# A change to a kernel

A Trainium2 kernel in Tile. Each change is traced through the code before it is run; then its result is given, and at the end why.

## The inputs

From the reference program:

~~~python
D_MODEL = 2048
BATCH = 1
SEQ = 256
DEPTH = 1
DEC_BATCH = 8
DEC_SEQ = 8
PAST_LEN = 2048
PAGE_SIZE = 128
MIX_WIDTH = D_MODEL
S5_WIDTH = MIX_WIDTH // 2
S5_GROUP = 16
S5_GROUPS = S5_WIDTH // S5_GROUP
S5_STATE = 64
RET_WIDTH = MIX_WIDTH - S5_WIDTH
RET_HEADS = 8
RET_HEAD_DIM = RET_WIDTH // RET_HEADS
RET_CHUNK = 128
ROPE_BASE = 10000.0
D_FF = ((8 * D_MODEL + 2) // 3 + 255) // 256 * 256
IN_WIDTH = S5_WIDTH + 4 * RET_WIDTH
NORM_EPS = 1e-6
kernel_name = "hybrid_s5_retention_decode_step"
_drawn_inputs = setup_inputs
def setup_inputs(seed: int = 0) -> dict:
    key = jax.random.key(seed)
    ks = jax.random.split(key, 24)
    nrm = jax.random.normal
    n_idx = jnp.arange(S5_STATE, dtype=jnp.float32)
    return {
        "x_prompt": nrm(ks[0], (BATCH, SEQ, D_MODEL), jnp.float32),
        "x_sample": nrm(ks[1], (DEC_BATCH, DEC_SEQ, D_MODEL), jnp.float32),
        "state_s5_re": 0.5 * nrm(ks[2], (DEPTH, DEC_BATCH, S5_GROUPS, S5_STATE), jnp.float32),
        "state_s5_im": 0.5 * nrm(ks[3], (DEPTH, DEC_BATCH, S5_GROUPS, S5_STATE), jnp.float32),
        "state_ret": 0.5 * nrm(ks[4], (DEPTH, DEC_BATCH, RET_HEADS, RET_HEAD_DIM, RET_HEAD_DIM), jnp.float32),
        "norm_mix": 1.0 + 0.02 * nrm(ks[5], (DEPTH, D_MODEL), jnp.float32),
        "w_in": nrm(ks[6], (DEPTH, D_MODEL, IN_WIDTH), jnp.float32) * D_MODEL ** -0.5,
        "s5_lambda_re": -0.5 + 0.01 * nrm(ks[7], (DEPTH, S5_GROUPS, S5_STATE), jnp.float32),
        "s5_lambda_im": math.pi * n_idx + 0.01 * nrm(ks[8], (DEPTH, S5_GROUPS, S5_STATE), jnp.float32),
        "s5_log_step": jax.random.uniform(ks[9], (DEPTH, S5_GROUPS), jnp.float32,
                                          minval=math.log(1e-3), maxval=math.log(1e-1)),
        "s5_b_re": nrm(ks[10], (DEPTH, S5_GROUPS, S5_STATE, S5_GROUP), jnp.float32) * (2 * S5_GROUP) ** -0.5,
        "s5_b_im": nrm(ks[11], (DEPTH, S5_GROUPS, S5_STATE, S5_GROUP), jnp.float32) * (2 * S5_GROUP) ** -0.5,
        "s5_c_re": 0.5 * nrm(ks[12], (DEPTH, S5_GROUPS, S5_GROUP, S5_STATE), jnp.float32),
        "s5_c_im": 0.5 * nrm(ks[13], (DEPTH, S5_GROUPS, S5_GROUP, S5_STATE), jnp.float32),
        "s5_d": nrm(ks[14], (DEPTH, S5_WIDTH), jnp.float32),
        "s5_w_glu": nrm(ks[15], (DEPTH, S5_WIDTH, S5_WIDTH), jnp.float32) * S5_WIDTH ** -0.5,
        "s5_b_glu": 0.02 * nrm(ks[16], (DEPTH, S5_WIDTH), jnp.float32),
        "ret_gn_w": 1.0 + 0.02 * nrm(ks[17], (DEPTH, RET_WIDTH), jnp.float32),
        "w_out": nrm(ks[18], (DEPTH, MIX_WIDTH, D_MODEL), jnp.float32) * MIX_WIDTH ** -0.5,
        "norm_ffn": 1.0 + 0.02 * nrm(ks[19], (DEPTH, D_MODEL), jnp.float32),
        "w_ffn_in": nrm(ks[20], (DEPTH, D_MODEL, 2 * D_FF), jnp.float32) * D_MODEL ** -0.5,
        "w_ffn_out": nrm(ks[21], (DEPTH, D_FF, D_MODEL), jnp.float32) * D_FF ** -0.5,
        "norm_final": 1.0 + 0.02 * nrm(ks[22], (D_MODEL,), jnp.float32),
    }
def setup_inputs(seed=0):
    import zlib
    import numpy as np
    out = dict(_drawn_inputs(seed))
    spreads = {}
    factors = {'s5_lambda_re': 18.931,
     's5_b_glu': 28.218,
     'ret_gn_w': 6.929,
     'norm_ffn': 4.316,
     'norm_final': 7.994}
    for name, (base, spread) in spreads.items():
        noise = np.random.default_rng([zlib.crc32(name.encode()), seed]).standard_normal(out[name].shape)
        drawn = base * np.exp(spread * noise) if base else spread * noise
        out[name] = __import__('jax').numpy.asarray(drawn.astype(out[name].dtype))
    for name, factor in factors.items():
        out[name] = (out[name] * factor).astype(out[name].dtype)
    return out
~~~

## The kernel

This version passes the check below. Parts that the changes do not touch are left out, as marked.

~~~python
import heapq
from contextlib import ExitStack
from math import factorial
import numpy as np
import concourse.bass as bass
import concourse.tile as tile
from concourse import mybir
from concourse._compat import with_exitstack
from concourse.masks import make_identity
F32 = mybir.dt.float32
F32R = mybir.dt.float32r
I32 = mybir.dt.int32
AF = mybir.ActivationFunctionType
ALU = mybir.AluOpType
ADD, SUB, MUL = ALU.add, ALU.subtract, ALU.mult
PSUM = bass.MemoryType.PSUM
P = 128
D = 2048
KT = D // P
NP, NB, NS = 256, 8, 8
N = NP + NB * NS
H = 8
DF = 5632
FT = DF // P
FCH = 4
FCT = FT // FCH
EPS = 1e-6
LPAST = 2048
CH = 4
NCP = NP // CH
NC = N // CH
TAIL = ((0, 1), (1, 2), (2, 3), (3, 5), (5, 8), (8, 11))
NPAIR = 32
MAGIC = 12582912.0
WP2 = (4, 3, 3)
PI_PARTS = (3.140625, 9.67502593994140625e-4, 1.509957990978376432e-7)
LN2_PARTS = (0.693359375, -2.12194440e-4)
@with_exitstack
def hybrid_kernel(ctx, tc, xT, w_in, w_out, w_glu, w_fi, w_fo, vecs, s5p, bc, x0,
                  r0, trig, masks, kdec, bmask, gq,
                  yT, s5p_o, s5s_o, rp_o, rs_o):
    nc = tc.nc
    pe, act, dve, pool, sp = nc.tensor, nc.scalar, nc.vector, nc.gpsimd, nc.sync
    cst = ctx.enter_context(tc.tile_pool(name="cst", bufs=1))
    wp = ctx.enter_context(tc.tile_pool(name="wp", bufs=1))
    ps_acc = ctx.enter_context(tc.tile_pool(name="ps_acc", bufs=2, space=PSUM))
    def f(t):
        return t.bitcast(F32)
    ident = cst.tile([P, P], F32, name="ident")
    make_identity(nc, ident)
    ones = cst.tile([P, P], F32, name="ones")
    pool.memset(ones, 1.0)
    vec = cst.tile([P, vecs.shape[1]], F32, name="vec")
    bmk = cst.tile([P, 4], F32, name="bmk")
    kv = cst.tile([P, H, P], F32, name="kv")
# ... lines 56 to 60 left out
    def v(nm, i):
        return vec[:, voff[nm] + i:voff[nm] + i + 1]
# ... lines 63 to 68 left out
    def spawn(gen, delay=0.0):
        clk.n += 1
        heapq.heappush(clk.heap, (clk.now + delay, clk.n, gen))
    def run_due(flush=False):
        while clk.heap and (flush or clk.heap[0][0] <= clk.now):
            t, _, gen = heapq.heappop(clk.heap)
            clk.now = max(clk.now, t)
            try:
                d = next(gen)
            except StopIteration:
                continue
            spawn(gen, d)
    def mm(cost, *a, **k):
        pe.matmul(*a, **k)
        clk.now += cost
    def tr(out, in_):
        m = in_.shape[0]
        pe.transpose(out, in_, ident[:m, :m])
        clk.now += 0.12
    onesr = ones.bitcast(F32R)
    def keep_warm(n):
        pt = ps_acc.tile([P, 512], F32, name="warm_ps", tag="acc", bufs=2)
        for _ in range(n):
            pe.matmul(pt, onesr, onesr.unsqueeze(1).to_broadcast([P, 4, P]), start=True, stop=True)
    wpool = [wp, (3, 3, 3)]
    def wload(src, nk, offset=3000):
        out = []
        with tc.high_priority(offset=offset):
            for k0 in range(0, nk, 8):
                m = min(8, nk - k0)
                raw, hi, lo = (wpool[0].tile([P, 8, P], d, name=n, tag=n, bufs=wpool[1][i])
                               for i, (n, d) in enumerate((("raw", F32), ("hi", F32R), ("lo", F32R))))
                sp.dma_start(raw[:, :m], src[:, k0:k0 + m])
                act.copy(hi[:, :m], raw[:, :m])
                dve.tensor_tensor(lo[:, :m], raw[:, :m], f(hi[:, :m]), SUB)
                out += [(hi[:, i], lo[:, i]) for i in range(m)]
        return out
    def gemm(name, src, nk, xhi, xlo, ps=None, ws=None):
        ws = ws or wload(src, nk)
        if ps is None:
            pt = ps_acc.tile([P, 512], F32, name=name, tag="acc", bufs=2)
            ps = pt[:, :N]
        for k, (hi, lo) in enumerate(ws):
            pe.matmul(ps, hi, xhi[:, k], start=k == 0, stop=False)
            pe.matmul(ps, hi, xlo[:, k], start=False, stop=False)
# ... lines 114 to 118 left out
    def gemm_late(name, src, n0, ks, nk, xhi, xlo):
        ws = [wload(src(n0 + i), nk) for i in range(2)]
        pss = []
        for k0, k1 in ((0, ks), (ks, nk)):
            for i in range(2):
                if not k0:
                    pss.append(ps_acc.tile([P, 512], F32, name=name, tag="acc", bufs=2)[:, :N])
# ... lines 126 to 134 left out
    def ts(out, a, s1, o1, s2=None, o2=None):
        if o2 is None:
            dve.tensor_scalar(out, a, s1, None, o1)
        else:
            dve.tensor_scalar(out, a, s1, s2, o1, o2)
        return out
    def tt(out, a, b, op):
        dve.tensor_tensor(out, a, b, op)
        return out
    def stt(out, a, s, b, o1, o2):
        dve.scalar_tensor_tensor(out, a, s, b, o1, o2)
        return out
    def rsqrt(t, y, tmp):
        ts(y.bitcast(I32), t.bitcast(I32), -0.5, MUL, float(0x1EF759DF), ADD)
        for _ in range(3):
            tt(tmp, y, y, MUL)
            tt(tmp, tmp, t, MUL)
            stt(y, tmp, 1.5, y, ADD, MUL)
    STARTS = (0, 128, 192)
    def rstd_bcast(pool_, acc, ps_of, tag, last=None, dl=5.0, ytok=None):
        def sums(a, name):
            ps = ps_of(name)
            for i, s in enumerate(STARTS):
                mm(0.1, ps[:, i:i + 1], a[:, s:s + P], ones[:, 0:1], start=True, stop=True)
            return ps[:, 0:3]
        ms = pool_.tile([P, 3], F32, name="ms", tag=tag + "ms")
        y = pool_.tile([P, 3], F32, name="ry", tag=tag + "ry")
        if ytok is not None:
            ytok.append(y)
        tmp = pool_.tile([P, 3], F32, name="rt", tag=tag + "rt")
# ... lines 165 to 168 left out
            ts(ms, ps, -0.5 / D, MUL, -0.5 * EPS, ADD)
            if last is not None:
                stt(ms, sums(last(), "ps_l"), -0.5 / D, ms, MUL, ADD)
            if last is not None:
                keep_warm(9)
            rsqrt(ms, y, tmp)
        yield dl
        ps2 = ps_of("ps_r2")
        for i, s in enumerate(STARTS):
            mm(0.22, ps2[:, s:s + P], y[:, i:i + 1].to_broadcast([P, P]), ident, start=True,
               stop=True)
        yield ps2[:, :N]
    retpool = ctx.enter_context(ExitStack())
    s5stack = ExitStack()
    xgstack = ExitStack()
    xg = xgstack.enter_context(tc.tile_pool(name="xg", bufs=1))
    mp = retpool.enter_context(tc.tile_pool(name="mp", bufs=1, side="right"))
    ps_m = retpool.enter_context(tc.tile_pool(name="ps_m", bufs=2, space=PSUM))
    ps_v = retpool.enter_context(tc.tile_pool(name="ps_v", bufs=1, space=PSUM))
    up = retpool.enter_context(tc.tile_pool(name="up", bufs=1, side="right"))
    s5 = s5stack.enter_context(tc.tile_pool(name="s5", bufs=1, side="right"))
    ps_b = s5stack.enter_context(tc.tile_pool(name="ps_b", bufs=1, space=PSUM))
    ps_y = s5stack.enter_context(tc.tile_pool(name="ps_y", bufs=1, space=PSUM))
    def misc(name):
        return ps_m.tile([P, 512], F32, name=name, tag="misc", bufs=2)
    xhi = xg.tile([P, KT, N], F32R, name="xhi")
    xlo = xg.tile([P, KT, N], F32R, name="xlo")
    rbc = mp.tile([P, N], F32, name="rbc")
    rtok = mp.tile([P, 3], F32, name="rtok")
    csr = mp.tile([P, 2, N], F32, name="csr")
    kdc = mp.tile([P, H, 3], F32, name="kdc")
    gqt = mp.tile([P, H, NS], F32, name="gqt")
    retp = mp.tile([P, H, N], F32, name="retp")
    qgs = [mp.tile([P, NB, 32], F32, name=f"qg{i}") for i in range(2)]
    for i in range(2):
        pool.memset(qgs[i], 0.0)
    smp = mp.tile([P, NB, 32], F32, name="smp")
    pool.memset(smp, 0.0)
    u32 = up.tile([P, 8, N], F32, name="u32")
    xrs = [u32[:, 0:4], u32[:, 4:8], retp[:, 0:4], retp[:, 4:8]]
    last_ins = {}
    def split_x(c, i0, i1):
        xr = xrs[c]
        for i in range(i0, i1):
            k = 4 * c + i
            if k == 0 or c == 3 and i % 2:
                ts(xhi[:, k], xr[:, i], v("g_mix", k), MUL)
            else:
                a_ = act.mul(xhi[:, k], xr[:, i], v("g_mix", k))
                last_ins["act"] = a_
            last_ins["dve"] = dve.scalar_tensor_tensor(xlo[:, k], xr[:, i], v("g_mix", k), f(xhi[:, k]), MUL, SUB)
    def square_x():
        for xr in xrs:
            act.activation(xr, xr, AF.Square)
        a = retp[:, 0:4]
        tt(a, a, retp[:, 4:8], ADD)
        tt(u32[:, 0:4], u32[:, 0:4], u32[:, 4:8], ADD)
        tt(a, a, u32[:, 0:4], ADD)
        tt(a[:, 0:2], a[:, 0:2], a[:, 2:4], ADD)
        tt(a[:, 0], a[:, 0], a[:, 1], ADD)
        return a[:, 0]
    NE = 8
    prm = s5.tile([P, 3, NPAIR], F32, name="prm")
    x0t = s5.tile([P, 2, NPAIR, NB], F32, name="x0t")
    tab = s5.tile([P, 2, NPAIR, NCP], F32, name="tab", tag="tab", bufs=1)
    rr = s5.tile([P, NPAIR], F32, name="rr")
    r4 = s5.tile([P, NPAIR], F32, name="r4")
    ff = s5.tile([P, 2, NPAIR], F32, name="ff")
    lp = s5.tile([P, 2, CH, NPAIR], F32, name="lp")
    gp = s5.tile([P, 2, CH - 1, NPAIR], F32, name="gp")
    lpc = s5.tile([P, 8, 2, 8, CH], F32, name="lpc")
    gpc = s5.tile([P, 8, 2, 8, CH], F32, name="gpc")
    ecs = s5.tile([P, 2 * NE, NPAIR], F32, name="ecs")
    lx0 = s5.tile([P, 2, NPAIR, NB], F32, name="lx0")
    endp = s5.tile([P, 2, NPAIR], F32, name="endp")
    ends = s5.tile([P, 2, 2, NPAIR, NB], F32, name="ends")
    d0s = [s5.tile([P, 2, 4, NCP], F32, name=f"d0{i}") for i in range(2)]
    xps = [s5.tile([P, 2, 4, NC], F32, name=f"xp{i}") for i in range(2)]
    cls_ = [s5.tile([P, 2, 4, CH + 1, 32], F32, name=f"cl{i}") for i in range(2)]
    bl = s5.tile([P, 8, CH, 32], F32, name="bl")
    kbd = s5.tile([P, CH, P], F32, name="kbd")
    for t_ in (*d0s, *xps, bl, kbd):
        pool.memset(t_, 0.0)
    scr = [None, 0]
    def newscr(i):
        scr[0] = cls_[i].rearrange("p r j t h -> p (r j t h)")
        scr[1] = 0
    def T(shape):
        n = int(np.prod(shape[1:]))
        a = scr[0][:, scr[1]:scr[1] + n]
        scr[1] += n
        if len(shape) == 3:
            a = a.rearrange("p (a b) -> p a b", b=shape[2])
        return a
    def vexp(out, x, shape):
        xc = ts(T(shape), x, -87.0, ALU.max, 88.0, ALU.min)
        n = ts(T(shape), xc, 1.4426950408889634, MUL, MAGIC, ADD)
        n = ts(n, n, MAGIC, SUB)
        r = stt(T(shape), n, -LN2_PARTS[0], xc, MUL, ADD)
        r = stt(r, n, -LN2_PARTS[1], r, MUL, ADD)
        q = T(shape)
        ts(q, r, 1.0 / 5040, MUL, 1.0 / 720, ADD)
        for cf in (1 / 120, 1 / 24, 1 / 6, 0.5, 1.0, 1.0):
# ... lines 272 to 281 left out
    def s5_step():
        newscr(0)
        dt_ = T(sh)
        vexp(dt_, prm[:, 2], sh)
        return dt_
    def s5_params(dt_):
# ... lines 288 to 291 left out
        nn = ts(T(she), ang, float(1 / np.pi), MUL, MAGIC, ADD)
        ts(nn, nn, MAGIC, SUB)
        for part in PI_PARTS:
            stt(ang, nn, -part, ang, MUL, ADD)
        par = ts(T(she), nn, 0.5, MUL, MAGIC, ADD)
        ts(par, par, MAGIC, SUB)
        stt(par, nn, 0.5, par, MUL, SUB)
        tt(par, par, par, MUL)
        ts(par, par, -8.0, MUL, 1.0, ADD)
# ... lines 301 to 304 left out
        for kk in (9, 7, 5, 3, 1):
            tt(q, q, a2, MUL)
            ts(q, q, (1.0 if (kk // 2) % 2 == 0 else -1.0) / factorial(kk), ADD)
        tt(q, q, ang, MUL)
        tt(es[:, 0::3], q, par, MUL)
        q = T(she)
        ts(q, a2, -1.0 / factorial(14), MUL, 1.0 / factorial(12), ADD)
        for kk in (10, 8, 6, 4, 2, 0):
            tt(q, q, a2, MUL)
            ts(q, q, (1.0 if (kk // 2) % 2 == 0 else -1.0) / factorial(kk), ADD)
        tt(ec[:, 0::3], q, par, MUL)
        for l in range(2):
# ... lines 317 to 320 left out
            tt(u2, s_, s_, MUL)
            tt(ec[:, l + 1::3][:, :n], u1, u2, SUB)
            stt(es[:, l + 1::3][:, :n], c_, 2.0, s_, MUL, MUL)
        for g in range(4):
            if g == 0:
                for _ in s5_tables(ec, es, g):
                    pass
            else:
                spawn(s5_tables(ec, es, g), max(0.0, T0 - 40.0 + 2 * PER * g - clk.now))
        newscr(1)
# ... lines 331 to 345 left out
        t4 = tt(T(sh), nr, prm[:, 1], MUL)
        tt(t3, t3, t4, SUB)
        tt(ff[:, 1], t3, rden, MUL)
        r2 = tt(T(sh), rr, rr, MUL)
        tt(r4, r2, r2, MUL)
        def cmul(o, a, b, shape):
            u1, u2 = T(shape), T(shape)
            tt(u1, a[0], b[0], MUL)
            tt(u2, a[1], b[1], MUL)
            tt(o[0], u1, u2, SUB)
            tt(u1, a[0], b[1], MUL)
            tt(u2, a[1], b[0], MUL)
            tt(o[1], u1, u2, ADD)
        def ri(t, i):
            return (t[:, 0, i], t[:, 1, i])
        def rep_(t, n):
            return tuple(t[:, q].unsqueeze(1).to_broadcast([P, n, NPAIR]) for q in range(2))
        cmul(ri(lp, 1), ri(lp, 0), ri(lp, 0), sh)
        cmul(ri(lp, slice(2, 4)), rep_(lp[:, :, 1], 2), ri(lp, slice(0, 2)), [P, 2, NPAIR])
        cmul(ri(gp, slice(0, 3)), rep_(ff, 3), ri(lp, slice(0, 3)), [P, 3, NPAIR])
        newscr(0)
        def b8(a):
            return a.unsqueeze(2).to_broadcast(shx)
        cmul((lx0[:, 0], lx0[:, 1]), (x0t[:, 0], x0t[:, 1]), (b8(lp[:, 0, 3]), b8(lp[:, 1, 3])), shx)
        for t_ in cls_:
            pool.memset(t_, 0.0)
        for q in range(2):
            for d in range(2):
                o = lpc[:, :, q, 4 * d:4 * d + 4]
                act.mul(o, lp[:, q].rearrange("p e (c j) -> p c j e", j=4), -1.0 if d > q else 1.0)
                o = gpc[:, :, q, 4 * d:4 * d + 4]
                act.copy(o[:, :, :, 0], ff[:, q].rearrange("p (c j) -> p c j", j=4))
                act.copy(o[:, :, :, 1:], gp[:, q].rearrange("p e (c j) -> p c j e", j=4))
    def s5_tables(ec, es, g):
        js = slice(8 * g, 8 * g + 8)
        pool.memset(tab[:, 0, js, 0:1], 1.0)
        pool.memset(tab[:, 1, js, 0:1], 0.0)
        m, lev = 1, 2
        while m < NCP:
            shm = [P, 8, m]
            er = ec[:, lev, js].unsqueeze(2)
            ei = es[:, lev, js].unsqueeze(2)
            c0, s0 = tab[:, 0, js, 0:m], tab[:, 1, js, 0:m]
            c1, s1 = tab[:, 0, js, m:2 * m], tab[:, 1, js, m:2 * m]
            if m == 1:
                pool.tensor_copy(c1, er)
                pool.tensor_copy(s1, ei)
            else:
                er, ei = er.to_broadcast(shm), ei.to_broadcast(shm)
                ta = s5.tile([P, 8, 32], F32, name="ta", tag="ta", bufs=1)[:, :, :m]
                pool.tensor_tensor(c1, c0, er, MUL)
                pool.tensor_tensor(ta, s0, ei, MUL)
                pool.tensor_tensor(c1, c1, ta, SUB)
                pool.tensor_tensor(ta, s0, er, MUL)
                pool.tensor_tensor(s1, c0, ei, MUL)
                pool.tensor_tensor(s1, s1, ta, ADD)
            m *= 2
            lev += 1
            yield 2.0 if g else 0.0
    s5_state = {}
    raws = {}
    def load_bc(c):
        if c < 8:
            raws[c] = s5.tile([P, 2, 8, 16], F32, name="raw_bc", tag="raw_bc", bufs=3)
            sp.dma_start(raws[c], bc[:, c])
    def s5_chunk(c):
        load_bc(c + 2)
        js = slice(4 * c, 4 * c + 4)
        cl, xp, d0 = cls_[c % 2], xps[c % 2], d0s[c % 2]
        up_ = s5.tile([P, CH, NC], F32, name="up_", tag="up_", bufs=2)
        act.copy(up_, u32[:, c].rearrange("p (c s) -> p s c", s=CH))
        kst = s5.tile([P, 4, NC], F32, name="kst", tag="kst", bufs=1)
        for j in range(4):
            for e in range(CH):
                sp.dma_start(kst[32 * e:32 * e + 32, j], up_[32 * j:32 * j + 32, CH - 1 - e])
        raw = raws[c]
        for q in range(2):
            for g in range(2):
                act.mul(cl[64 * g:64 * g + 64, q, :, 0, 16 * g:16 * g + 16],
                        raw[64 * g:64 * g + 64, 1, 4 * q:4 * q + 4], 1.0 - 2.0 * q)
        act.copy(d0[:, :, :, 1:], r4[:, js].unsqueeze(1).unsqueeze(3).to_broadcast([P, 2, 4, NCP - 1]))
        shm = [P, 8, CH, 16]
        for w_, pc in ((0, gpc), (1, lpc)):
            m1, m2 = (s5.tile(shm, F32, name=f"m{q}", tag=f"m{q}", bufs=1) for q in range(2))
            b_ = raw[:, w_].unsqueeze(2).to_broadcast(shm)
            tt(m1, b_, pc[:, c, 0].unsqueeze(3).to_broadcast(shm), MUL)
            tt(m2, b_, pc[:, c, 1].unsqueeze(3).to_broadcast(shm), MUL)
            for g in range(2):
                ps_, hs = slice(64 * g, 64 * g + 64), slice(16 * g, 16 * g + 16)
                if w_ == 0:
                    tt(bl[ps_, 0:4, :, hs], m1[ps_, 0:4], m2[ps_, 4:8], SUB)
                    tt(bl[ps_, 4:8, :, hs], m1[ps_, 4:8], m2[ps_, 0:4], ADD)
                else:
                    tt(cl[ps_, 0, :, 1:, hs], m1[ps_, 0:4], m2[ps_, 4:8], SUB)
                    tt(cl[ps_, 1, :, 1:, hs], m1[ps_, 4:8], m2[ps_, 0:4], SUB)
        yield DL["b1"]
        bst = s5.tile([P, 8, P], F32, name="bst", tag="bst", bufs=1)
        for q in range(2):
            pt = misc("pt")
            for i in range(4):
                tr(pt[:, P * i:P * i + P], bl[:, 4 * q + i].rearrange("p e h -> p (e h)"))
            pv = pt.rearrange("p (i s) -> p i s", s=P)
            act.copy(bst[:, 4 * q:4 * q + 4], pv)
        yield DL["k1"]
        pk_ = misc("pk_")
        for q in range(2):
            for j in range(4):
                mm(0.05, pk_[32 * j:32 * j + 32, 0:P], bl[:, 4 * q + j, 0],
                   cl[:, q, j, 0:CH].rearrange("p t h -> p (t h)"), start=q == 0, stop=q == 1,
                   tile_position=(0, 32 * j))
        for j in range(4):
            r = slice(32 * j, 32 * j + 32)
            act.copy(kbd[r, :, r], pk_[r, 0:P].rearrange("p (d h) -> p d h", h=32))
        yield DL["b2"]
        pb = ps_b.tile([P, 2, 512], F32, name="pb", tag="pb", bufs=1)
        for q in range(2):
            for j in range(4):
                o = pb[:, q, NC * j:NC * j + NC]
                i = 4 * q + j
                mm(0.2, o, bst[:, i], kst[:, j], start=True, stop=True)
        pv = pb[:, :, 0:4 * NC].rearrange("p r (j t) -> p r j t", t=NC)
        shr = [P, 2, 4, NCP]
        tb = [tab[:, q, js].unsqueeze(1).to_broadcast(shr) for q in range(2)]
        t = [s5.tile(shr, F32, name=f"t{q}", tag=f"m{q}", bufs=1) for q in range(2)]
        w = s5.tile(shr, F32, name="w", tag="w", bufs=1)
        for q in range(2):
            tt(t[q], pv[:, :, :, 0:NCP], tb[q], MUL)
        psm = pv[:, :, :, NCP:].rearrange("p r j (b q) -> p r j b q", q=2)
        for r in range(2):
            tt(ends[:, 0, r, js], psm[:, r, :, :, 0], lx0[:, r, js], ADD)
            act.copy(ends[:, 1, r, js], psm[:, r, :, :, 1])
        tt(w[:, 0], t[0][:, 0], t[1][:, 1], ADD)
        tt(w[:, 1], t[0][:, 1], t[1][:, 0], SUB)
        wf = w.rearrange("p r j t -> p (r j t)")
        dve.tensor_tensor_scan(wf, d0.rearrange("p r j t -> p (r j t)"), wf, 0.0, MUL, ADD)
        act.copy(endp[:, :, js], w[:, :, :, NCP - 1])
        t = [s5.tile(shr, F32, name=f"v{q}", tag=f"m{q}", bufs=1) for q in range(2)]
        for q in range(2):
            tt(t[q], w, tb[q], MUL)
        tt(xp[:, 0, :, 1:NCP], t[0][:, 0, :, 0:NCP - 1], t[1][:, 1, :, 0:NCP - 1], SUB)
        tt(xp[:, 1, :, 1:NCP], t[0][:, 1, :, 0:NCP - 1], t[1][:, 0, :, 0:NCP - 1], ADD)
        xs = xp[:, :, :, NCP:].rearrange("p r j (b q) -> p r j b q", q=2)
        for r in range(2):
            act.copy(xs[:, r, :, :, 0], x0t[:, r, js])
            act.copy(xs[:, r, :, :, 1], ends[:, 0, r, js])
        yield DL["scan"]
        py = ps_y.tile([P, 512], F32, name="py", tag="y", bufs=1)
        for d in range(CH):
            mm(0.47 * (CH - d) / CH + 0.07, py[:, NC * d:N], kbd[:, d],
               up_[:, 0:CH - d].rearrange("p s c -> p (s c)"), start=d == 0, stop=False)
        yield DL["x"]
        for t in range(CH):
            for q in range(2):
                for j in range(4):
                    r = 32 * j
                    mm(0.04, py[r:r + 32, NC * t:NC * t + NC], cl[:, q, j, t + 1], xp[:, q, j],
                       start=False, stop=t == CH - 1 and q == 1, tile_position=(0, r))
        y1 = s5.tile([P, N], F32, name="y1", tag="up_", bufs=2)
        y2 = s5.tile([P, N], F32, name="y2", tag="kst", bufs=1)
        stt(y1.rearrange("p (c s) -> p c s", s=CH), u32[:, c].rearrange("p (c s) -> p c s", s=CH),
            v("d", c), py[:, 0:N].rearrange("p (s c) -> p c s", c=NC), MUL, ADD)
        act.activation(y2, y1, AF.Square)
        act.activation(y2, y2, AF.Identity, scale=0.044715, bias=ones[:, 0:1])
# ... lines 509 to 511 left out
        if c == 7:
            s5_state["done"] = True
    EVAC = 1500
    GN = 1000
    GAM = [1.0 - 2.0 ** (-5.0 - h) for h in range(H)]
    rot_t = {}
    def rot(ps, name):
        assert rot_t["ready"]
        with tc.high_priority(offset=EVAC):
            return rot_(ps, name)
    def rot_(ps, name):
        sw = mp.tile([P, N], F32, name="sw", tag="sw", bufs=1)
        act.copy(sw[0:64], ps[64:128])
        act.copy(sw[64:128], ps[0:64])
        a = mp.tile([P, N], F32, name=name, tag=name, bufs=1)
        tt(a, ps, csr[:, 0], MUL)
        tt(sw, sw, csr[:, 1], MUL)
        tt(a, a, sw, ADD)
        return a
    def head_k(h, q_, qg, k_, R):
        yield DL["k"]
        pst = misc("pst")
        for i, s in enumerate(STARTS):
            tr(pst[:, P * i:P * i + P], k_[:, s:s + P])
        kd = mp.tile([P, 2, P], F32, name="kd", tag="kd", bufs=1)
        for i in range(2):
            act.mul(kd[:, i], pst[:, P * i:P * i + P], kdc[:, h, i:i + 1])
        act.mul(kv[64:128, h], pst[64:128, 2 * P:3 * P], kdc[64:128, h, 2:3])
        pss = misc("pss")
        mm(0.43, pss[:, 0:256], k_[:, 0:P], q_[:, 0:256], start=True, stop=True)
        mm(0.22, pss[:, 256:384], k_[:, P:256], q_[:, P:256], start=True, stop=True)
        mm(0.22, pss[:, 384:448], k_[:, 192:320], q_[:, 256:320], start=True, stop=True)
        sm = mp.tile([P, 384], F32, name="sm", tag="sm", bufs=1)
        mk = R["mk"]
# ... lines 546 to 550 left out
    def head_v(h, v_, qg, rt, R):
        yield DL["v"]
        pst2 = misc("pst2")
        for i, s in enumerate(STARTS):
            tr(pst2[:, P * i:P * i + P], v_[:, s:s + P])
        vT = mp.tile([P, 3, P], F32, name="vT", tag="vT", bufs=1)
        for i in range(3):
            act.mul(vT[:, i], pst2[:, P * i:P * i + P], rtok[:, i:i + 1])
        act.copy(kv[0:64, h], vT[64:128, 2])
        yield DL["o"]
        kd, sm = R["kd"], R["sm"]
        po = ps_v.tile([P, 4, P], F32, name="po", tag="po", bufs=1)
        mm(0.22, po[:, 0], sm[:, 0:P], vT[:, 0], start=True, stop=True)
        mm(0.22, po[:, 1], sm[:, P:256], vT[:, 0], start=True, stop=False)
        mm(0.22, po[:, 1], sm[:, 256:384], vT[:, 1], start=False, stop=True)
        for g in range(2):
            mm(0.22, po[:, 2 + g], smp[:, 4 * g:4 * g + 4].rearrange("p b t -> p (b t)"), vT[:, 2],
               start=g == 0, stop=False, skip_group_check=True)
        for g in range(2):
            for j in range(4):
                mm(0.06, po[32 * j:32 * j + 32, 2 + g], qg[:, 4 * g + j], rt[:, 4 * g + j], start=False,
                   stop=True, tile_position=(0, 32 * j), skip_group_check=True)
        st = mp.tile([P, 4, 6], F32, name="st", tag="st", bufs=1)
        mv = mp.tile([P, 2, 4], F32, name="mv", tag="mv", bufs=1)
        y = mp.tile([P, 2, 4], F32, name="gy", tag="gy", bufs=1)
# ... lines 576 to 582 left out
        on = mp.tile([P, 4, P], F32, name="on", tag="on", bufs=1)
        for i in range(4):
            act.activation(on[:, i], po[:, i], AF.Identity, scale=y[:, 0, i:i + 1],
                           bias=y[:, 1, i:i + 1])
        psr = misc("psr")
        mm(0.22, psr[:, :P], kd[:, 0], vT[:, 0], start=True, stop=False)
        mm(0.22, psr[:, :P], kd[:, 1], vT[:, 1], start=False, stop=True)
        rp = mp.tile([P, P], F32, name="rp", tag="rp", bufs=1)
        act.copy(rp, psr[:, :P])
        sp.dma_start(rp_o[h], rp)
        yield DL["c"]
        pn = misc("pn")
        for i in range(4):
            tr(pn[:, P * i:P * i + P], on[:, i])
        pairs_ = ((pn[:, 0:NP], retp[:, h, 0:NP], slice(0, NP)),
                  (pn[:, NP:].rearrange("p (b t) -> p b t", t=32)[:, :, 0:NS],
                   retp[:, h, NP:].rearrange("p (b t) -> p b t", t=NS), slice(NP, N)))
        sg = R.get("sgt")
        for i_, o, sl in pairs_:
            if sg is None:
                act.mul(o, i_, v("gn", h))
            else:
                g_ = sg[:, sl]
                if sl.start:
                    g_ = g_.rearrange("p (b t) -> p b t", t=NS)
                stt(o, i_, v("gn", h), g_, MUL, MUL)
        R["gn"] = True
        if sg is not None:
            R["sg"] = True
    def proj(i):
        return gemm("ps_p", w_in[i], KT, xhi, xlo)
    HS = [{} for _ in range(H)]
    def dense_u(c):
        ps = proj(c)
        return ps
    def do_u(c):
        ps = proj(c)
        with tc.high_priority(offset=EVAC):
            tt(u32[:, c], ps, rbc, MUL)
        run_due()
    def do_q(h, ps=None):
        ps = proj(8 + 4 * h) if ps is None else ps
        R = HS[h]
        rt = mp.tile([P, NB, P], F32, name="rt", tag="rt", bufs=1)
        sp.dma_start(rt, r0[h])
        mk = mp.tile([P, 320], F32, name="mk", tag="mk", bufs=2)
        sp.dma_start(mk, masks[h])
        R["mk"] = mk
        q_ = rot(ps, "q_")
# ... lines 632 to 636 left out
    def do_k(h, ps=None):
        ps = proj(9 + 4 * h) if ps is None else ps
        R = HS[h]
        k_ = rot(ps, "k_")
        spawn(head_k(h, R["q_"], R["qg"], k_, R))
        run_due()
    def do_v(h, ps=None):
        ps = proj(10 + 4 * h) if ps is None else ps
        R = HS[h]
        v_ = mp.tile([P, N], F32, name="v_", tag="v_", bufs=1)
        with tc.high_priority(offset=EVAC):
            act.copy(v_, ps)
        spawn(head_v(h, v_, R["qg"], R["rt"], R))
        run_due()
    def sg_mul(h, sg):
        while "gn" not in HS[h]:
            yield 1.0
        if "sg" in HS[h]:
            return
        with tc.high_priority(offset=EVAC):
            tt(retp[:, h], retp[:, h], sg, MUL)
        HS[h]["sg"] = True
    def do_g(h):
        ps = proj(11 + 4 * h)
        sg = mp.tile([P, N], F32, name="sg", tag="sg", bufs=2)
        with tc.high_priority(offset=EVAC):
            tt(sg, ps, rbc, MUL)
        act.activation(sg, sg, AF.Silu)
        HS[h]["sgt"] = sg
        spawn(sg_mul(h, sg))
        run_due()
    DL = dict(b1=14.2, k1=2.2, b2=4.6, scan=15.6, x=2.2, k=5.5, v=6.1,
              o=2.2, u=6.0, c=10.0, n2=1.6, n2b=2.4, nm=7.8)
    T0, PER = 52.6, 34.0
    clk.now = 8.0
    ctx.enter_context(tc.manual_schedule(engines={mybir.EngineType.PE, mybir.EngineType.Pool}))
    warm = cst.tile([P, 1], F32, name="warm")
    act.activation(warm, ones[:, 0:1], AF.Silu)
    ws = [[], []]
    with tc.high_priority(offset=100000):
        with tc.manual_schedule(engines={mybir.EngineType.SP}):
            act.dma_start(vec, vecs)
            k0 = 0
            for b, k1 in enumerate((2, 4, 8, 12, 16)):
                c, q = k0 // 4, slice(k0 % 8, (k1 - 1) % 8 + 1)
                for i in range(2):
                    if k0 % 8 == 0:
                        raw = (wp.tile([P, 8, P], F32, name="raw", tag="raw", bufs=wpool[1][0]) if not c else
                               s5.tile([P, 8, P], F32, name="raw0", tag="bst", bufs=1) if not i else
                               mp.tile([P, 8, P], F32, name="raw1", tag="rt", bufs=1))
                        ws[i].append([raw] + [wp.tile([P, 8, P], F32R, name=n, tag=n, bufs=wpool[1][1])
                                              for n in ("hi", "lo")])
                xs = [slice(0, 1), slice(1, 2)] if not b else [slice(k0 % 4, (k1 - 1) % 4 + 1)]
                for i in range(2):
                    if i < len(xs):
                        sp.dma_start(xrs[c][:, xs[i]], xT[:, 4 * c + xs[i].start:4 * c + xs[i].stop])
                    sp.dma_start(ws[i][-1][0][:, q], w_in[i, :, k0:k1])
                if b == 2:
                    sp.dma_start(prm, s5p)
                for i in range(2):
                    raw, hi, lo = ws[i][-1]
                    if i < len(xs):
                        split_x(c, xs[i].start, xs[i].stop)
                    act.copy(hi[:, q], raw[:, q])
                    last_ins["lo"] = dve.tensor_tensor(lo[:, q], raw[:, q], f(hi[:, q]), SUB)
                k0 = k1
    with tc.issue_after(last_ins["lo"].ins):
        dt_ = s5_step()
    py0 = ps_y.tile([P, 512], F32, name="py0", tag="y", bufs=1)
    pb0 = ps_b.tile([P, 2, 512], F32, name="pb0", tag="pb", bufs=1)
    ps0, ps1 = py0[:, :N], pb0[:, 0, :N]
    keep_warm(8)
    for k0, k1 in ((0, 2), (2, 4), (4, 8), (8, 12), (12, 16)):
        for i, ps in enumerate((ps0, ps1)):
            for k in range(k0, k1):
                hi, lo = (t_[:, k % 8] for t_ in ws[i][k // 8][1:])
                pe.matmul(ps, hi, xhi[:, k], start=k == 0, stop=False)
                pe.matmul(ps, hi, xlo[:, k], start=False, stop=False)
                pe.matmul(ps, lo, xhi[:, k], start=False, stop=k == KT - 1)
                clk.now += 0.4
    with tc.issue_after(last_ins["act"].ins), tc.issue_after(last_ins["dve"].ins):
        accq = square_x()
    for t_, s_ in ((x0t, x0), (csr, trig), (kdc, kdec),
                   (bmk, bmask), (gqt, gq)):
        sp.dma_start(t_, s_)
    for c in range(2):
        load_bc(c)
    s5_params(dt_)
    ytok = []
    rg = rstd_bcast(s5, accq, misc, "n1", ytok=ytok)
    def finish_norm():
        next(rg)
        act.copy(rtok, ytok[0])
        yield 4.5
        rps = next(rg)
        with tc.high_priority(offset=EVAC):
            act.copy(rbc, rps)
            tt(csr[:, 0], csr[:, 0], rbc, MUL)
            tt(csr[:, 1], csr[:, 1], rbc, MUL)
        tt(u32[:, 0], ps0, rbc, MUL)
        tt(u32[:, 1], ps1, rbc, MUL)
        rot_t["ready"] = True
    spawn(finish_norm(), DL["nm"])
    def start_chunk(c):
        def g():
            yield 0.0
            yield from s5_chunk(c)
        spawn(g(), max(0.0, T0 + PER * c - clk.now))
# ... lines 745 to 747 left out
    pk = proj(9)
    pv = gemm("ps_p", w_in[10], KT, xhi, xlo, ps=misc("ps_pv")[:, :N])
    do_q(0, pq)
    do_k(0, pk)
    do_v(0, pv)
    for h in range(H):
        if h:
# ... lines 755 to 765 left out
    xp = ctx.enter_context(tc.tile_pool(name="xp", bufs=1, reuse_waits="tile"))
    x1 = xp.tile([P, KT, N], F32, name="x1")
    for c in range(4):
        sp.dma_start(x1[:, 4 * c:4 * c + 4], xT[:, 4 * c:4 * c + 4])
    def advance():
        clk.now = max(clk.now, clk.heap[0][0])
        run_due()
    while "done" not in s5_state:
        advance()
    def fin(out, src, m, shape):
        u1, u2 = T(shape), T(shape)
        tt(u1, src[0], m[0], MUL)
        tt(u2, src[1], m[1], MUL)
        tt(out[:, 0], u1, u2, SUB)
        tt(u1, src[0], m[1], MUL)
        tt(u2, src[1], m[0], MUL)
        tt(out[:, 1], u1, u2, ADD)
    newscr(1)
    finp = s5.tile([P, 2, NPAIR], F32, name="finp", tag="m0", bufs=1)
    fins = s5.tile([P, 2, NPAIR, NB], F32, name="fins", tag="m1", bufs=1)
    fin(finp.unsqueeze(3), [endp[:, r].unsqueeze(2) for r in range(2)],
        [tab[:, r, :, NCP - 1:] for r in range(2)], [P, NPAIR, 1])
    fin(fins, [ends[:, 0, r] for r in range(2)],
        [lp[:, r, CH - 1].unsqueeze(2).to_broadcast(shx) for r in range(2)], shx)
    tt(fins, fins, ends[:, 1], ADD)
    sp.dma_start(s5p_o, finp)
    sp.dma_start(s5s_o, fins)
    class Cols:
        def __init__(self):
            self.a = []
        def __getitem__(self, i):
            return self.a[i[1]]
    rhi, rlo = Cols(), Cols()
    def split_r(t_, h):
        with tc.high_priority(offset=EVAC):
            act.copy(t_[:, 0], retp[:, h])
            tt(t_[:, 1], retp[:, h], f(t_[:, 0]), SUB)
        rhi.a.append(t_[:, 0])
        rlo.a.append(t_[:, 1])
    r4a = s5.tile([P, 4, 2, N], F32R, name="r4a", tag="tab", bufs=1)
    for h in range(4):
# ... lines 807 to 810 left out
    rpl = rpool.enter_context(tc.tile_pool(name="rpl", bufs=1, reuse_waits="tile"))
    r4b = rpl.tile([P, 4, 2, N], F32R, name="r4b")
# ... lines 813 to 816 left out
    while clk.heap:
        advance()
    s5stack.close()
    gl = ExitStack()
    glp = gl.enter_context(tc.tile_pool(name="glp", bufs=1, side="right", reuse_waits="tile"))
    yhi = glp.tile([P, 8, N], F32R, name="yhi")
    ylo = glp.tile([P, 8, N], F32R, name="ylo")
    for c in range(8):
        act.mul(yhi[:, c], u32[:, c], 0.5)
        stt(ylo[:, c], u32[:, c], 0.5, f(yhi[:, c]), MUL, SUB)
    for n in range(KT):
        if n == 0:
            late = gemm_late("ps_o", lambda n: w_out[n, :, 8:16], 0, 4, 8, rhi, rlo)
        ps = late[n] if n < 2 else gemm("ps_o", w_out[n, :, 8:16], 8, rhi, rlo)
        tt(x1[:, n], x1[:, n], ps, ADD)
    rpool.close()
    zhi = glp.tile([P, 8, N], F32R, name="zhi")
    zlo = glp.tile([P, 8, N], F32R, name="zlo")
    for n in range(8):
        ps = gemm("ps_g", w_glu[n], 8, yhi, ylo)
        sg = glp.tile([P, N], F32, name="sgl", tag="sgl", bufs=2)
# ... lines 838 to 841 left out
    hp = ctx.enter_context(tc.tile_pool(name="hp", bufs=1, reuse_waits="tile"))
    hhi = hp.tile([P, KT, N], F32R, name="hhi")
    hlo = hp.tile([P, KT, N], F32R, name="hlo")
    acc2 = hp.tile([P, N], F32, name="acc2")
    rbc2 = hp.tile([P, N], F32, name="rbc2")
    def square(n, pl):
        s = pl.tile([P, N], F32, name="sqx", tag="sqx", bufs=2)
        act.activation(s, x1[:, n], AF.Square)
        return s
# ... lines 851 to 864 left out
    fp = ctx.enter_context(tc.tile_pool(name="fp", bufs=1, side="right", reuse_waits="tile"))
    ps_n = ctx.enter_context(tc.tile_pool(name="ps_n", bufs=2, space=PSUM))
    def norm_ps(name):
        return ps_n.tile([P, 512], F32, name=name, tag="n", bufs=2)
    def ffn_norm():
        rg = rstd_bcast(hp, acc2, norm_ps, "n2")
        next(rg)
        yield DL["n2b"]
        act.copy(rbc2, next(rg))
    SU = {}
    def states_split():
        kvh, kvl = (wp.tile([P, 8, P], F32R, name=n, tag=n, bufs=3) for n in ("hi", "lo"))
        act.copy(kvh, kv)
        tt(kvl, kv, f(kvh), SUB)
        SU["k"] = [wp.tile([P, 8, P], F32R, name="hi", tag="hi", bufs=3) for _ in range(2)]
        SU["v"] = [wp.tile([P, 8, P], F32R, name="lo", tag="lo", bufs=3) for _ in range(2)]
        for i in range(2):
            for a in range(4):
                d = slice(32 * a, 32 * a + 32)
                sp.dma_start(f(SU["k"][i][d]), f((kvh, kvl)[a // 2][64 + 32 * i:96 + 32 * i]))
                sp.dma_start(f(SU["v"][i][d]), f((kvh, kvl)[a % 2][32 * i:32 * i + 32]))
    def states_load(h):
        rt = wp.tile([P, NB, P], F32, name="raw", tag="raw", bufs=3)
        sp.dma_start(rt, r0[h])
        n = ("hi", "lo")[h % 2]
        vm = wp.tile([P, NB, P], F32R, name=n, tag=n, bufs=3)
        for i in range(2):
            tt(vm[:, 4 * i:4 * i + 4], f(SU["v"][i][:, h]).unsqueeze(1).to_broadcast([P, 4, P]),
               bmk.unsqueeze(2).to_broadcast([P, 4, P]), MUL)
        SU[h] = rt, vm
    def states_add(h):
        rt, vm = SU.pop(h)
        for i in range(2):
            q = slice(4 * i, 4 * i + 4)
            ps = norm_ps("psu")
            pe.matmul(ps, SU["k"][i][:, h], vm[:, q].rearrange("p b e -> p (b e)"), start=True, stop=True)
            stt(rt[:, q], rt[:, q], float(GAM[h] ** NS), ps.rearrange("p (b e) -> p b e", e=P), MUL, ADD)
        sp.dma_start(rs_o[h], rt)
    def ffn_in(c):
        ahi = fp.tile([P, FCT, N], F32R, name="ahi", tag="ahi", bufs=2)
        alo = fp.tile([P, FCT, N], F32R, name="alo", tag="alo", bufs=2)
        for i in range(FCT):
# ... lines 907 to 910 left out
            g = fp.tile([P, N], F32, name="fg", tag="fg", bufs=2)
# ... lines 912 to 916 left out
            u = fp.tile([P, N], F32, name="fu", tag="fu", bufs=2)
# ... lines 918 to 929 left out
    wp2 = ctx.enter_context(tc.tile_pool(name="wp2", bufs=1, reuse_waits="tile"))
    acc3 = fp.tile([P, N], F32, name="acc3")
# ... lines 932 to 967 left out
def _host(inp):
# ... lines 969 to 972 left out
    A = {}
    A["xT"] = c(x.T.reshape(KT, P, N).transpose(1, 0, 2))
    def blk(w):
        k, n = w.shape
        return c(w.reshape(k // P, P, n // P, P).transpose(2, 1, 0, 3))
# ... lines 978 to 989 left out
    def st(a):
        return a.reshape(NPAIR, 2 * 64).T
    ls = np.repeat(g("s5_log_step")[0][:, None], 64, 1)
    A["s5p"] = c(np.stack([st(g("s5_lambda_re")[0]), st(g("s5_lambda_im")[0]), st(ls)], 1))
    def pairs(k, tr):
        a = g(k)[0]
        a = a.transpose(0, 2, 1) if tr else a
        return a.reshape(8, 4, P, 16).transpose(2, 0, 1, 3)
# ... lines 998 to 1004 left out
    pos = np.concatenate([np.arange(NP, dtype=f),
                          np.tile(f(LPAST) + np.arange(NS, dtype=f), NB)])
# ... lines 1007 to 1015 left out
    same = (tt_[None, :] // 8) == (tt_[:, None] // 8)
# ... lines 1017 to 1026 left out
_OUTS = {"yT": (P, KT, N), "s5p_o": (P, 2, NPAIR), "s5s_o": (P, 2, NPAIR, NB),
         "rp_o": (H, P, P), "rs_o": (H, P, NB, P)}
def kernel(**inputs):
    import concourse.bacc as bacc
    from concourse.bass_utils import run_bass_kernel_spmd
    A = _host(inputs)
    nc = bacc.Bacc("TRN2", target_bir_lowering=False, num_devices=1)
    args = [nc.dram_tensor(k, a.shape, F32, kind="ExternalInput").ap() for k, a in A.items()]
    args += [nc.dram_tensor(k, s, F32, kind="ExternalOutput").ap() for k, s in _OUTS.items()]
# ... lines 1036 to 1038 left out
    R = r.results[0]
# ... lines 1040 to 1048 left out
~~~

## The check

Each version is built for the chip and then run in the instruction-level simulator with its race detector on. The run must end, and the outputs must be finite and agree with the reference within bounds. A version can fail by a data race, a semaphore race, a deadlock, NaN or inf, wrong values, a read of memory that it has not written, or a refusal by the build. The simulator fills memory that was never written with NaN and refuses most reads of bytes that still belong to an earlier tile. Tile gives a tile its slot at its first write; tiles of one tag take their slots in the order in which the code first writes them, while other ready work may be reordered; a deadlock over slots is found when the kernel is built. The race detector takes semaphore waits and drains, with what follows from them, as order. Queue order serves between TensorE's matmuls and transposes, except in the row-tile case below; on another engine it does not order a compute instruction's write after an earlier compute instruction's read, whatever the distance. It also counts as data races, when nothing orders them, two engines on one PSUM bank and 32-partition quadrant, reads included; two matmuls from different row tiles of one tiling mode into one bank and quadrant; and two Pool instructions in which different Q7 cores both read or both write the same 16 partitions, the cores being counted from each operand's start partition. A wait on an engine's compute instruction covers its earlier compute instructions. Most reads of SBUF or PSUM bytes last written under another tensor's name are refused, padding included.

## Change 1, to the kernel above

~~~diff
--- before.py
+++ after.py
@@ -187,6 +187,7 @@
     ps_v = retpool.enter_context(tc.tile_pool(name="ps_v", bufs=1, space=PSUM))
     up = retpool.enter_context(tc.tile_pool(name="up", bufs=1, side="right"))
     s5 = s5stack.enter_context(tc.tile_pool(name="s5", bufs=1, side="right"))
+    drm = s5stack.enter_context(tc.tile_pool(name="drm", bufs=2, space=bass.MemoryType.DRAM))
     ps_b = s5stack.enter_context(tc.tile_pool(name="ps_b", bufs=1, space=PSUM))
     ps_y = s5stack.enter_context(tc.tile_pool(name="ps_y", bufs=1, space=PSUM))
     def misc(name):
@@ -245,9 +246,9 @@
     d0s = [s5.tile([P, 2, 4, NCP], F32, name=f"d0{i}") for i in range(2)]
     xps = [s5.tile([P, 2, 4, NC], F32, name=f"xp{i}") for i in range(2)]
     cls_ = [s5.tile([P, 2, 4, CH + 1, 32], F32, name=f"cl{i}") for i in range(2)]
-    bl = s5.tile([P, 8, CH, 32], F32, name="bl")
+    bl0 = s5.tile([P, 2, 2, 2, 32], F32, name="bl0")
     kbd = s5.tile([P, CH, P], F32, name="kbd")
-    for t_ in (*d0s, *xps, bl, kbd):
+    for t_ in (*d0s, *xps, bl0, kbd):
         pool.memset(t_, 0.0)
     scr = [None, 0]
     def newscr(i):
@@ -414,10 +415,12 @@
         cl, xp, d0 = cls_[c % 2], xps[c % 2], d0s[c % 2]
         up_ = s5.tile([P, CH, NC], F32, name="up_", tag="up_", bufs=2)
         act.copy(up_, u32[:, c].rearrange("p (c s) -> p s c", s=CH))
+        via = drm.tile([2, 4, CH, 16, NC], F32, name="via", tag="via", bufs=2)
+        for e in range(CH):
+            sp.dma_start(via[:, :, e].rearrange("p j h c -> (p j) h c"), up_[:, CH - 1 - e])
         kst = s5.tile([P, 4, NC], F32, name="kst", tag="kst", bufs=1)
-        for j in range(4):
-            for e in range(CH):
-                sp.dma_start(kst[32 * e:32 * e + 32, j], up_[32 * j:32 * j + 32, CH - 1 - e])
+        for i in range(2):
+            sp.dma_start(kst[64 * i:64 * i + 64], via[i].rearrange("j e h c -> (e h) j c"))
         raw = raws[c]
         for q in range(2):
             for g in range(2):
@@ -430,27 +433,31 @@
             b_ = raw[:, w_].unsqueeze(2).to_broadcast(shm)
             tt(m1, b_, pc[:, c, 0].unsqueeze(3).to_broadcast(shm), MUL)
             tt(m2, b_, pc[:, c, 1].unsqueeze(3).to_broadcast(shm), MUL)
+            if w_ == 0:
+                bl = s5.tile([P, 2, 2, 2, CH, 16], F32, name="bl", tag="bl", bufs=1)
+                for r, (a, b, op) in enumerate(((m1[:, 0:4], m2[:, 4:8], SUB), (m1[:, 4:8], m2[:, 0:4], ADD))):
+                    a, b = (t_.rearrange("p (u q) e h -> p u q (e h)", q=2) for t_ in (a, b))
+                    tt(bl[:, r].rearrange("p q u e h -> p u q (e h)"), a, b, op)
+                for g in range(2):
+                    ps_ = slice(64 * g, 64 * g + 64)
+                    act.copy(bl0[ps_, :, :, :, 16 * g:16 * g + 16], bl[ps_, :, :, :, 0])
+                continue
             for g in range(2):
                 ps_, hs = slice(64 * g, 64 * g + 64), slice(16 * g, 16 * g + 16)
-                if w_ == 0:
-                    tt(bl[ps_, 0:4, :, hs], m1[ps_, 0:4], m2[ps_, 4:8], SUB)
-                    tt(bl[ps_, 4:8, :, hs], m1[ps_, 4:8], m2[ps_, 0:4], ADD)
-                else:
+                if w_:
                     tt(cl[ps_, 0, :, 1:, hs], m1[ps_, 0:4], m2[ps_, 4:8], SUB)
                     tt(cl[ps_, 1, :, 1:, hs], m1[ps_, 4:8], m2[ps_, 0:4], SUB)
         yield DL["b1"]
-        bst = s5.tile([P, 8, P], F32, name="bst", tag="bst", bufs=1)
-        for q in range(2):
-            pt = misc("pt")
-            for i in range(4):
-                tr(pt[:, P * i:P * i + P], bl[:, 4 * q + i].rearrange("p e h -> p (e h)"))
-            pv = pt.rearrange("p (i s) -> p i s", s=P)
-            act.copy(bst[:, 4 * q:4 * q + 4], pv)
+        bst = s5.tile([P, 8, P], F32, name="bst", tag="bst", bufs=1)[:, 0:4]
+        pt = misc("pt")
+        for i in range(4):
+            tr(pt[:, P * i:P * i + P], bl[:, i // 2, i % 2].rearrange("p u e h -> p (u e h)"))
+        act.copy(bst, pt.rearrange("p (i s) -> p i s", s=P))
         yield DL["k1"]
         pk_ = misc("pk_")
         for q in range(2):
             for j in range(4):
-                mm(0.05, pk_[32 * j:32 * j + 32, 0:P], bl[:, 4 * q + j, 0],
+                mm(0.05, pk_[32 * j:32 * j + 32, 0:P], bl0[:, q, j % 2, j // 2],
                    cl[:, q, j, 0:CH].rearrange("p t h -> p (t h)"), start=q == 0, stop=q == 1,
                    tile_position=(0, 32 * j))
         for j in range(4):
@@ -458,22 +465,27 @@
             act.copy(kbd[r, :, r], pk_[r, 0:P].rearrange("p (d h) -> p d h", h=32))
         yield DL["b2"]
         pb = ps_b.tile([P, 2, 512], F32, name="pb", tag="pb", bufs=1)
-        for q in range(2):
-            for j in range(4):
-                o = pb[:, q, NC * j:NC * j + NC]
-                i = 4 * q + j
-                mm(0.2, o, bst[:, i], kst[:, j], start=True, stop=True)
-        pv = pb[:, :, 0:4 * NC].rearrange("p r (j t) -> p r j t", t=NC)
+        for i in range(4):
+            for u in range(2):
+                for g in range(2):
+                    us, gs = slice(64 * u, 64 * u + 64), slice(64 * g, 64 * g + 64)
+                    mm(0.04, pb[gs, u, NC * i:NC * i + NC], bst[us, i, gs], kst[us, 2 * (i % 2) + g],
+                       start=True, stop=True, tile_position=(64 * u, 64 * g))
+        pvs = [pb[:, u, 0:4 * NC].rearrange("p (r q t) -> p r q t", r=2, q=2) for u in range(2)]
         shr = [P, 2, 4, NCP]
         tb = [tab[:, q, js].unsqueeze(1).to_broadcast(shr) for q in range(2)]
         t = [s5.tile(shr, F32, name=f"t{q}", tag=f"m{q}", bufs=1) for q in range(2)]
         w = s5.tile(shr, F32, name="w", tag="w", bufs=1)
         for q in range(2):
-            tt(t[q], pv[:, :, :, 0:NCP], tb[q], MUL)
-        psm = pv[:, :, :, NCP:].rearrange("p r j (b q) -> p r j b q", q=2)
+            for u in range(2):
+                us = slice(2 * u, 2 * u + 2)
+                tt(t[q][:, :, us], pvs[u][:, :, :, 0:NCP], tb[q][:, :, us], MUL)
         for r in range(2):
-            tt(ends[:, 0, r, js], psm[:, r, :, :, 0], lx0[:, r, js], ADD)
-            act.copy(ends[:, 1, r, js], psm[:, r, :, :, 1])
+            for u in range(2):
+                us = slice(4 * c + 2 * u, 4 * c + 2 * u + 2)
+                psm = pvs[u][:, r, :, NCP:].rearrange("p q (b s) -> p q b s", s=2)
+                tt(ends[:, 0, r, us], psm[:, :, :, 0], lx0[:, r, us], ADD)
+                act.copy(ends[:, 1, r, us], psm[:, :, :, 1])
         tt(w[:, 0], t[0][:, 0], t[1][:, 1], ADD)
         tt(w[:, 1], t[0][:, 1], t[1][:, 0], SUB)
         wf = w.rearrange("p r j t -> p (r j t)")
~~~

### Trace

1. The hunks in order.
- New pool `drm` in DRAM, bufs=2, on `s5stack`.
- Persistent `bl` [P,8,4,32] replaced by `bl0` [P,2,2,2,32], zeroed by `pool.memset`.
- `kst` is filled through DRAM tile `via` [2,4,4,16,80]: four stores from `up_`, two loads.
- New per-chunk `bl` [P,2,2,2,4,16], tag "bl", written by DVE; `bl0` filled by ACT.
- `bst` cut to `[:, 0:4]`; four transposes into one `misc` bank.
- `pk_` matmuls take `bl0[:, q, j % 2, j // 2]`.
- `pb` matmuls become 16 tiles of 64×64 at `tile_position=(64*u, 64*g)`, bank u.
- Readers of `pb` use `pvs[u]`.

2. What does `via` hold? N=320, CH=4, NC=80. The store `via[:, :, e].rearrange("p j h c -> (p j) h c")` has shape [8,16,80]; the source `up_[:, CH-1-e]` is [128,80]; both hold 10240 elements. The merge is regular: the stride of j is 4·16·80=5120 and of p 20480=4·5120. In linear order partition ρ=16·G+h goes to `via[G//4, G%4, e, h]`, G=0..7. G=0 is partitions 0-15, G=5 is 80-95 at via[1,1], G=7 is 112-127 at via[1,3]. The printed lines hold no earlier DMA whose two sides differ in shape; the Trainium skill, DMA: Bandwidth & Descriptors, picks the engine count as a divisor of both sides' slowest dims, which allows differing dims: here 8 and 128 give 8. The SBUF side takes partitions from dim 0 only, the last dim is contiguous (320 bytes), both sides are F32 so no cast, and each element is named once.

3. What does `kst` hold? `via[i].rearrange("j e h c -> (e h) j c")` is [64,4,80]; e stride 1280 = 16·80, so the merge is regular. `kst[64i+16e+h, j] = up_[16(4i+j)+h, 3-e]`. All 128 partitions and four j are written. All four e slices of `via` are stored before the loads in trace order, under the name `via`; Tile tracks the pool tile and makes the loads wait. The only readers of `via` are those loads, which need the single "kst" slot; `y2` of a chunk takes that slot after `kst` of the next chunk, and the `pb` matmuls that read this `kst` do not depend on `y2`, so likely no cycle forms.

4. What does `bl` hold? Old: `bl[64g.., 4r+j, e, 16g+h]`, j the pair, zero off the diagonal. New: `m1[:, 0:4]` split as "(u q)" gives j=2u+q; the output view `p q u e h -> p u q (e h)` gives `bl[p, r, q, u, e, h]` = value for pair 2u+q, r=0 SUB, r=1 ADD, the same operands as the removed lines. All operands start at partition 0, three free dims [2,2,64], all bytes written. The `continue` skips only the `w_` branch. `m1`/`m2` reuse for `w_=1` waits on these two DVE reads through the tag release.

5. `bl0`: `act.copy(bl0[ps_, :, :, :, 16g:16g+16], bl[ps_, :, :, :, 0])`, shape [64,2,2,2,16] on both sides. Is that too many dims? The three dims of 2 merge on both sides: strides 128,64,32 in `bl0` and 256,128,64 in `bl`; even unmerged it is four free dims. Off-diagonal halves keep the memset zero, written under `bl0`. `bl0[:, q, j%2, j//2]` is r=q, pair 2(j//2)+j%2=j: j=0→[0,0], j=1→[1,0], j=2→[0,1], j=3→[1,1]. It is [128,32], equal to old `bl[:, 4q+j, 0]`. The next chunk's ACT write after the PE read is a cross-engine dependency on one tile, which Tile guards.

6. `bst`: transpose i reads `bl[:, i//2, i%2]`, contiguous 128 columns (u e h). So `bst[64u+16e+h, i, 64g+s]` is the coefficient for r=i//2, pair 2u+i%2, group g, state s. `pt` columns 0-511 are all written before the single copy. Only `bst[:, 0:4]` is read afterwards, so the unwritten half of the slot, last held by `raw0` or an earlier `bst`, is untouched.

7. Do the `pb` operands match? Pair j=2u+q, group g has channels 32j+16g, G=4u+2q+g. `kst[us, 2*(i%2)+g]` is G=4u+2q+g, with rows (e,h) matching `bst`. Check i=0,u=0,g=0: G=0. i=1,u=1,g=1: pair 3, G=7, partitions 112-127, old rows 32·3+16. i=3,u=0,g=1: r=1, pair 1, G=3. The row position 64u equals the start partition of both operands; the column position 64g equals the output's start partition. K=64, M=64, 80 columns; the last ends at column 320, inside the bank.

8. Do row tiles collide in PSUM? `pb` is [P,2,512] fp32, so index u is a separate 2 KiB bank. Row tile 0 writes only `pb[:, 0]`, row tile 64 only `pb[:, 1]`. Within a bank, g=0 writes quadrants 0-1 and g=1 quadrants 2-3 from the same row tile. The Trainium skill, PSUM — Partial Sum Buffer, allows column tiles to share a bank and forbids it for row tiles; `pb[gs, u, ...]` with row `64 * u` keeps to that. The earlier writer `pb0[:, 0]` uses full tiles and is read by DVE in `tt(u32[:, 1], ps1, rbc, MUL)`, one of the reads that the slot's release waits for. Neighbouring PE work is full-row, a different tiling mode, into other tiles. Every matmul has `start=True, stop=True`; per the same page, that clears bits and not data, and nothing accumulates, so columns of earlier i survive.

9. Readers of `pb`. `pvs[u][p, r, q, t]` has column (2r+q)·80+t, and i=2r+q agrees with step 6. `t[q][:, :, 2u:2u+2]` receives pairs 2u, 2u+1 with `tb` sliced alike, shape [128,2,2,64]; both u fill the tile. One PSUM input per instruction. `psm` is [128,2,8,2]; `ends[:, 0, r, us]` with c=0,u=0: pairs 0:2; c=7,u=1: 30:32, shape [128,2,8]. DVE and ACT both read bank u; both accesses are within the tile `pb`, and Tile serializes same-bank pairs of two engines within a tensor. With u as the bank, ACT on bank 0 may overlap DVE on bank 1, which is a different bank. All 128 partitions × 320 columns of both banks are written.

10. Space. SBUF: removed 4096 bytes; added `bl0` 1024 and `bl` 2048; the "bst" tag stays 4096. Net −1024 per partition. PSUM pools are unchanged, with one `misc` allocation fewer per chunk. Slot order for "bl" (bufs=1): chunk c+1 writes after chunk c's transposes and `bl0` copies, all traced earlier, since chunks start 34 apart and these reads come at 14.2. Lines 509-511 of `s5_chunk` are left out; they follow `y2` and the diff does not touch them.

11. Weighing. No fault is found on the printed lines. The riskiest new access is the row-tiled matmul set, closed by `pb[gs, u, ...]` with `tile_position=(64 * u, 64 * g)`, one bank per row tile. Next is the [128,80] to [8,16,80] store into `via`, whose element order agrees with the loads; a refusal by the build there is the residual risk. The forecast is a pass.

Verdict before the run: it passes the check (chance of passing: 77 in 100).

### Result

The version passed the check.

## Why change 1 passed

A near version failed with a data race:

~~~text
PsumBankConflict: PSUM bank conflict (core 0): PE WRITE(pb_1220) and the earlier PE WRITE(pb_1220) both use PSUM bank 6, partitions 0-31, and nothing orders them: the earlier instruction is PE instruction #523 and engine PE is only synchronized with PE instructions through #454. PSUM collision: two Tensor Engine matmuls from different row tiles (stationary operands at SBUF partitions 64 and 0, tiling mode 64x64) write the same PSUM bank quadrant (partitions 0-63 and 0-63) without ordering. The PE array runs different row tiles of one tiling mode concurrently; on trn2 this is NRT error 1004 (PSUM_COLLISION) at 4 or more fp32 columns per matmul and silently wrong sums at 1-2 columns.
[cut]
~~~

From that version to this one:

~~~diff
--- before.py
+++ after.py
@@ -468,11 +468,9 @@
         for i in range(4):
             for u in range(2):
-                r, q = i // 2 ^ u, i % 2
-                j = 2 * u + q
                 for g in range(2):
                     us, gs = slice(64 * u, 64 * u + 64), slice(64 * g, 64 * g + 64)
-                    mm(0.04, pb[gs, r, NC * j:NC * j + NC], bst[us, 2 * r + q, gs], kst[us, 2 * q + g],
+                    mm(0.04, pb[gs, u, NC * i:NC * i + NC], bst[us, i, gs], kst[us, 2 * (i % 2) + g],
                        start=True, stop=True, tile_position=(64 * u, 64 * g))
-        pv = pb[:, :, 0:4 * NC].rearrange("p r (j t) -> p r j t", t=NC)
+        pvs = [pb[:, u, 0:4 * NC].rearrange("p (r q t) -> p r q t", r=2, q=2) for u in range(2)]
         shr = [P, 2, 4, NCP]
         tb = [tab[:, q, js].unsqueeze(1).to_broadcast(shr) for q in range(2)]
@@ -480,9 +478,13 @@
         w = s5.tile(shr, F32, name="w", tag="w", bufs=1)
         for q in range(2):
-            tt(t[q], pv[:, :, :, 0:NCP], tb[q], MUL)
-        psm = pv[:, :, :, NCP:].rearrange("p r j (b q) -> p r j b q", q=2)
+            for u in range(2):
+                us = slice(2 * u, 2 * u + 2)
+                tt(t[q][:, :, us], pvs[u][:, :, :, 0:NCP], tb[q][:, :, us], MUL)
         for r in range(2):
-            tt(ends[:, 0, r, js], psm[:, r, :, :, 0], lx0[:, r, js], ADD)
-            act.copy(ends[:, 1, r, js], psm[:, r, :, :, 1])
+            for u in range(2):
+                us = slice(4 * c + 2 * u, 4 * c + 2 * u + 2)
+                psm = pvs[u][:, r, :, NCP:].rearrange("p q (b s) -> p q b s", s=2)
+                tt(ends[:, 0, r, us], psm[:, :, :, 0], lx0[:, r, us], ADD)
+                act.copy(ends[:, 1, r, us], psm[:, :, :, 1])
         tt(w[:, 0], t[0][:, 0], t[1][:, 1], ADD)
         tt(w[:, 1], t[0][:, 1], t[1][:, 0], SUB)
~~~

The riskiest place is the set of 16 matmuls per chunk into `pb`, which use 64x64 tiles from two row tiles. The deciding rule comes from the Trainium skill, PSUM — Partial Sum Buffer: column tiles may share a bank, while different row tiles may not use one bank at the same time. The message states the same rule.

In the passing version `pb[gs, u, NC * i:NC * i + NC]` and `tile_position=(64 * u, 64 * g)` share the index u. Row tile 0 writes only `pb[:, 0]` and row tile 64 only `pb[:, 1]`.

The near version wrote `pb[gs, r, ...]` with `r, q = i // 2 ^ u, i % 2`. For i=0,1 row tile u writes bank u; for i=2,3 the banks swap, so each bank receives both row tiles with only queue order between them. The message names stationary operands at partitions 64 and 0, outputs on partitions 0-63 (g=0), bank 6. The pair is likely a matmul at i=2 against an earlier one at i=0 or 1. Disjoint columns did not help, because the rule goes by bank and quadrant.

The rewritten readers through `pvs[u]` follow the new layout, column block i=2r+q. The chip was not run.

The trace in hindsight. The forecast was right. Step 8 decided it: bank index u equals the row tile, and the near version's conflict shows what that line prevents.

The result settles, for the build and the simulator, the open doubt of steps 2 and 11 about the [128,80] to [8,16,80] store into `via`, and the "bl" slot order of step 10. Step 2 inferred legality from a rule about engine counts, which was a guess. Step 10 rested partly on left-out lines of `s5_chunk`. Behaviour on the chip: not run.

To carry over. When full matmuls are split into row tiles, list for every trip of the loop which PSUM bank and quadrant each row tile writes. One bank and quadrant must not receive two row tiles of one tiling mode with only queue order between them, even at disjoint columns or several instructions apart.
